# A change to a kernel

A Trainium2 kernel in Tile for eight cores. Each change is traced through the code before it is run; then its result is given, and at the end why.

## The inputs

From the reference program:

~~~python
D_MODEL = 1024
BATCH = 1
SEQ = 2048
DEPTH = 1
GRID_W = 64
CTX_LEN = 256
HEAD_DIM = 64
ATT_W = D_MODEL // 2
NA_HEADS = ATT_W // HEAD_DIM
NA_ROWS_MAX = 8
NA_COLS = 16
NA_QCOLS = 16
SG_W = D_MODEL // 4
SG_GROUPS = 4
SG_CHUNK = 128
CV_W = D_MODEL // 4
CV_GROUPS = 4
CV_KERNEL = 31
MIX_W = ATT_W + SG_W + CV_W
N_IN = 3 * ATT_W + 2 * SG_W + 2 * CV_W
D_FF = 256 * ((8 * D_MODEL // 3 + 255) // 256)
FFN_KERNEL = 3
EPS = 1e-6
NEG_INF = -1e30
kernel_name = "hybrid_natten_gmlp_conformer_dit"
_drawn_inputs = setup_float32
def setup_float32(seed: int = 0) -> dict:
    key = jax.random.key(0)
    ks = jax.random.split(key, 24)
    D = D_MODEL
    def n(k, shape, s):
        return jax.random.normal(k, shape, jnp.float32) * s
    return {
        "x": n(ks[0], (BATCH, SEQ, D), 1.0),
        "c": n(ks[1], (BATCH, D), 1.0),
        "ctx": n(ks[2], (BATCH, CTX_LEN, D), 1.0),
        "c_ctx": n(ks[3], (D,), 1.0),
        "ada_w": n(ks[4], (DEPTH, D, 6 * D), 0.5 * D ** -0.5),
        "ada_b": n(ks[5], (DEPTH, 6 * D), 0.02),
        "norm1_g": 1.0 + n(ks[6], (DEPTH, D), 0.05),
        "w_in": n(ks[7], (DEPTH, D, N_IN), D ** -0.5),
        "na_rpb": n(ks[8], (DEPTH, NA_HEADS, 2 * NA_ROWS_MAX - 1, 2 * NA_COLS - 1), 0.5),
        "sg_norm_g": 1.0 + n(ks[9], (DEPTH, SG_W), 0.05),
        "sg_norm_b": n(ks[10], (DEPTH, SG_W), 0.02),
        "sg_w": n(ks[11], (DEPTH, SG_GROUPS, SG_CHUNK, SG_CHUNK), SG_CHUNK ** -0.5),
        "sg_b": 1.0 + n(ks[12], (DEPTH, SG_GROUPS, SG_CHUNK), 0.1),
        "cv_w": n(ks[13], (DEPTH, CV_KERNEL, CV_W), CV_KERNEL ** -0.5),
        "cv_b": n(ks[14], (DEPTH, CV_W), 0.02),
        "cv_norm_g": 1.0 + n(ks[15], (DEPTH, CV_W), 0.05),
        "cv_norm_b": n(ks[16], (DEPTH, CV_W), 0.02),
        "w_out": n(ks[17], (DEPTH, MIX_W, D), MIX_W ** -0.5),
        "norm2_g": 1.0 + n(ks[18], (DEPTH, D), 0.05),
        "ffn_w_up": n(ks[19], (DEPTH, D, 2 * D_FF), D ** -0.5),
        "ffn_conv_w": n(ks[20], (DEPTH, FFN_KERNEL, D_FF), FFN_KERNEL ** -0.5),
        "ffn_conv_b": n(ks[21], (DEPTH, D_FF), 0.02),
        "ffn_w_down": n(ks[22], (DEPTH, D_FF, D), D_FF ** -0.5),
        "final_norm_g": 1.0 + n(ks[23], (D,), 0.05),
    }
def setup_float32(seed=0):
    import zlib
    import numpy as np
    out = dict(_drawn_inputs(seed))
    spreads = {}
    factors = {'ctx': 3.263,
     'norm1_g': 4.757,
     'na_rpb': 7.868,
     'sg_norm_g': 8.0,
     'sg_norm_b': 22.964,
     'sg_b': 5.053,
     'cv_b': 48.034,
     'cv_norm_g': 51.378,
     'cv_norm_b': 174.631,
     'norm2_g': 3.609,
     'ffn_conv_b': 26.999}
    for name, (base, spread) in spreads.items():
        noise = np.random.default_rng([zlib.crc32(name.encode()), seed]).standard_normal(out[name].shape)
        drawn = base * np.exp(spread * noise) if base else spread * noise
        out[name] = __import__('jax').numpy.asarray(drawn.astype(out[name].dtype))
    for name, factor in factors.items():
        out[name] = (out[name] * factor).astype(out[name].dtype)
    return out
def setup_inputs():
    return {k: jnp.asarray(v).astype(jnp.bfloat16) for k, v in setup_float32(0).items()}
~~~

## The kernel

This version passes the check below. Parts that the changes do not touch are left out, as marked.

~~~python
import contextlib
import numpy as np
import ml_dtypes
import concourse.bass as bass
import concourse.tile as tile
from concourse import mybir
from concourse.libnrt import (
    PhysicalAddress,
    get_dma_mask_from_physical,
    logical_to_physical_core_id,
)
F32 = mybir.dt.float32
BF = mybir.dt.bfloat16
ACT = mybir.ActivationFunctionType
ALU = mybir.AluOpType
AX = mybir.AxisListType
ALL = ("core_a", "core_b", "hbm")
NC8 = [list(range(8))]
HS = 664
def input_shard_spec():
    return {
        "ctx": (None, ALL, None),
    }
def _mask_table():
    m = np.zeros((8, 4, 32, 2, 12, 40), np.float32)
    for core in range(8):
        for rq in range(4):
            sr = min(max(4 * core + rq - 4, 0), 24)
            for half in range(2):
                for cq in range(32):
                    sc = min(max(half * 32 + cq - 8, 0), 48)
                    kr = 4 * core - 4 + np.arange(12)[:, None]
                    kc = 24 * half + np.arange(40)[None, :]
                    ok = (kr >= sr) & (kr < sr + 8) & (kc >= sc) & (kc < sc + 16)
                    m[core, rq, cq, half] = np.where(ok, 0.0, 1e30)
    return m.reshape(8, 128, 960).astype(ml_dtypes.bfloat16)
def _edge_table():
    e = np.ones((8, 128, 2), np.float32)
    e[0, :, 0] = 0.0
    e[7, :, 1] = 0.0
    return e
def _peer(arm, r):
    base = arm.logical - arm.logical % 8
    ph = logical_to_physical_core_id(base + r, arm.node_id_4, trn_type="TRN2")
    return PhysicalAddress.from_phys(ph, node_id=arm.node_id_4), get_dma_mask_from_physical(
        arm.pa.phys, ph
    )
def _pick(mask, n):
    es = [e for e in range(16) if mask >> e & 1][:n]
    assert len(es) == n, (hex(mask), n)
    return sum(1 << e for e in es)
def _two_masks(m1, m2):
    if bin(m1).count("1") <= bin(m2).count("1"):
        a = _pick(m1, 8)
        b = _pick(m2 & ~a, 8)
    else:
        b = _pick(m2, 8)
        a = _pick(m1 & ~b, 8)
    return a, b
LAT = {("pe", "dve"): 0.2, ("pe", "act"): 0.2, ("dve", "dve"): 0.12, ("act", "act"): 0.1}
class Sched:
    def __init__(self):
        self.t = {}
    def add(self, name, eng, dur, deps, prio, emit, alloc=None, until=(), ready=0.0):
        self.t[name] = (eng, dur, deps, prio, emit, alloc, until, ready)
    def order(self, prio=lambda n, p: p, caps=(("pT", 2), ("a", 1))):
        caps = dict(caps)
        end, free = {}, {}
        hist = {tag: [] for tag in caps}
        left, seq = dict(self.t), []
        ndep = {n: len(v[2]) for n, v in left.items()}
        users = {}
        for n, v in left.items():
            for d in v[2]:
                users.setdefault(d, []).append(n)
        avail = {n for n in left if not ndep[n]}
        base = {n: left[n][7] for n in avail}
        while left:
            best = {}
            for n in avail:
                eng, dur, deps, p, emit, alloc, until, ready = left[n]
                e = max(base[n], free.get(eng, 0.0))
                if alloc:
                    h = hist[alloc]
                    if len(h) >= caps[alloc]:
                        old = h[len(h) - caps[alloc]]
                        if any(u not in end for u in old):
                            continue
                        e = max(e, max(end[u] for u in old) + 0.1)
                best.setdefault(eng, []).append((e, -prio(n, p), n))
            assert best, ("stuck", sorted(left))
            pick = None
            for eng, c in best.items():
                m = min(x[0] for x in c)
                x = min((x for x in c if x[0] <= m + 0.02), key=lambda x: x[1:])
                if pick is None or x[0] < pick[0]:
                    pick = x
            e, _, n = pick
            eng, dur, deps, p, emit, alloc, until, ready = left.pop(n)
            avail.remove(n)
            end[n] = free[eng] = e + dur
            if alloc:
                hist[alloc].append(until)
            seq.append((e, n))
            for u in users.get(n, ()):
                ndep[u] -= 1
                if not ndep[u]:
                    avail.add(u)
                    ue = left[u][0]
                    base[u] = max(
                        [left[u][7]]
                        + [end[d] + (LAT.get((self.t[d][0], ue), 0.1)) for d in left[u][2]]
                    )
        return seq, end
    def run(self):
        for _, n in self.order()[0]:
            self.t[n][4]()
BIAS1, VL, ADA2, WG = 3.0, 3.0, 0.0, 0.0
ACT_CP = (1, 4, 7, 10, 13)
def kernel(tc, ins, outs):
    nc = tc.nc
    sp, act, dve, pool, pe = nc.sync, nc.scalar, nc.vector, nc.gpsimd, nc.tensor
    out = outs[0]
    x2d = ins["x"][0]
    ENG = mybir.EngineType
    mask_d = nc.inline_tensor(_mask_table(), name="mask_tab")
    edge_d = nc.inline_tensor(_edge_table(), name="edge_tab")
    ident_d = nc.inline_tensor(np.eye(128).astype(ml_dtypes.bfloat16), name="ident_tab")
    tab_d = nc.dram_tensor("rpb_tab", [32 * (8 * HS + 1)], BF)
    vd = nc.dram_tensor("v_rows", [768, 520], BF)
    outbuf = nc.dram_tensor("outbuf", [8, 256, 1024], BF)
    es = contextlib.ExitStack()
    with es:
        es.enter_context(tc.manual_schedule(engines={ENG.Pool, ENG.SP}))
        cp = es.enter_context(tc.sbuf_pool(name="const", bufs=1))
        AR = es.enter_context(tc.sbuf_pool(name="arena", bufs=1))
        tp = es.enter_context(tc.sbuf_pool(name="tmp", bufs=2))
        class Region:
            def __init__(self, base, size):
                self.cur, self.end = base, base + size
            def tile(self, shape, dt=BF, name="t"):
                n = int(np.prod(shape[1:])) * mybir.dt.size(dt)
                n = (n + 31) // 32 * 32
                off = self.cur
                self.cur += n
                assert self.cur <= self.end, (name, self.cur, self.end)
                return AR.tile(shape, dt, name=name, offset=off)
        def tmp(n=256, dt=F32):
            return tp.tile([128, 288], F32, tag="f", name="ftmp", bufs=6)[:, 0:n]
        K = 1024
        w_in = Region(0, 40 * K).tile([128, 8, 2560], BF, name="w_in")
        w_out = Region(40 * K, 16 * K).tile([128, 8, 1024], BF, name="w_out")
        diag = Region(64 * K, 16 * K).tile([128, 62, 128], BF, name="diag")
        ada2 = Region(80 * K, 8 * K).tile([128, 8, 512], BF, name="ada2")
        EA = Region(88 * K, 20 * K)
        A = Region(108 * K, 40 * K)
        mod_a1 = cp.tile([128, 8, 4], F32, name="mod_a1")
        mod_a2 = cp.tile([128, 8, 4], F32, name="mod_a2")
        kvc = cp.tile([128, 8, 8, 32], BF, name="kvc")
        kall = cp.tile([128, 3, 4, 256], BF, name="kall")
        eprev = cp.tile([128, 8], BF, name="eprev")
        enext = cp.tile([128, 8], BF, name="enext")
        cc = es.enter_context(
            tc.collective(
                replica_groups=NC8,
                shared_outs=[
                    mod_a1[:], mod_a2[:], kvc[:], kall[:], vd[:, :], eprev[:], enext[:],
                    outbuf[:, :, :],
# ... lines 169 to 174 left out
        rowsc = cp.tile([16, 128], BF, name="rowsc")
        rows0 = cp.tile([64, 128], BF, name="rows0")
        ident = cp.tile([128, 128], BF, name="ident")
# ... lines 178 to 180 left out
        xs = EA.tile([128, 2, 1024], BF, name="xs")
        xh = EA.tile([64, 1024], BF, name="xh")
        ada1 = EA.tile([128, 8, 256], BF, name="ada1")
        ada_src = ins["ada_w"][0].rearrange("(k p) c -> p k c", p=128)
        def load_x(j):
            sp.dma_start(out=xs[:, j, :], in_=x2d[bass.ds(spid * 256 + 128 * j, 128), :])
        def load_ada1(k):
            sp.dma_start(out=ada1[:, k : k + 4], in_=ada_src[:, k : k + 4, bass.ds(spid * 256, 256)])
# ... lines 189 to 198 left out
        rows2 = cp.tile([62, 128], BF, name="rows2")
        sp.dma_start(out=rows2[:], in_=ins["cv_w"][0].rearrange("k (a b) -> (k a) b", b=128))
        tb = A.tile([8, HS], BF, name="tb")
# ... lines 202 to 206 left out
        def load_win(lo):
            for k in range(8):
                sp.dma_start(out=w_in[:, k, lo : lo + 512], in_=win_src[:, k, lo : lo + 512])
        load_win(512)
        dve.tensor_scalar(out=tb[:], in0=tb[:], scalar1=-1.0, scalar2=None, op0=ALU.mult)
        sp.dma_start(
            out=bass.AP(tab_d, 0, [[HS, 8], [8 * HS + 1, 32], [1, HS]]),
# ... lines 214 to 216 left out
        mask = A.tile([128, 2, 480], BF, name="mask")
# ... lines 218 to 221 left out
        biash = [A.tile([128, 8, 736], BF, name=f"bias{i}") for i in range(2)]
        def load_bias(half):
            for rq in range(4):
                off = 32 + (3 - rq) * 40 + (7 if half else 15)
                sp.dma_start(
                    out=biash[half][
                        rq * 32 : rq * 32 + 32, :, half * 256 : half * 256 + 480
                    ],
                    in_=bass.AP(tab_d, off, [[8 * HS, 32], [HS, 8], [1, 480]]),
                )
# ... lines 232 to 234 left out
        rows1 = cp.tile([102, 128], BF, name="rows1")
# ... lines 236 to 243 left out
        sgw = A.tile([128, 4, 128], BF, name="sgw")
        sp.dma_start(out=sgw[:], in_=ins["sg_w"][0].rearrange("g p q -> p g q"))
        sng = A.tile([128, 256], BF, name="sng")
        snb = A.tile([128, 256], BF, name="snb")
        sp.dma_start(out=sng[:], in_=ins["sg_norm_g"][0:1, :].partition_broadcast(128))
        sp.dma_start(out=snb[:], in_=ins["sg_norm_b"][0:1, :].partition_broadcast(128))
        edge = cp.tile([128, 2], F32, name="edge")
        sp.dma_start(out=edge[:], in_=edge_d[bass.ds(spid, 1), :, :].rearrange("o p c -> (o p) c"))
        eps = cp.tile([128, 1], F32, name="eps")
        dve.memset(eps[:], 1e-6)
        junk = cp.tile([128, 1], F32, name="junk")
        act.activation(junk[:], eps[:], ACT.Tanh)
        ones = cp.tile([128, 128], BF, name="ones")
        dve.memset(ones[:], 1.0)
        bd = cp.tile([128, 128], BF, name="bd")
# ... lines 259 to 261 left out
        cen = cp.tile([128, 128], BF, name="cen")
        dve.tensor_tensor(out=cen[:], in0=ident[:], in1=bd[:], op=ALU.subtract)
        nhalf = cp.tile([128, 1], F32, name="nhalf")
        dve.memset(nhalf[:], -0.5)
        onesf = cp.tile([128, 128], F32, name="onesf")
        dve.memset(onesf[:], 1.0)
        bd2 = cp.tile([128, 2], BF, name="bd2")
# ... lines 269 to 271 left out
        ss = cp.tile([128, 3], F32, name="ss")
# ... lines 273 to 275 left out
        def mm_tile(shape, dt=F32, name="mm"):
            return ps.tile(shape, dt, tag="a", name=name, bufs=8)
        colsc = cp.tile([128, 16], F32, name="colsc")
# ... lines 279 to 281 left out
        th = cp.tile([128, 16], F32, name="th")
# ... lines 283 to 286 left out
        cs = cp.tile([128, 8, 2], BF, name="cs")
        dve.tensor_scalar(
            out=cs[:].rearrange("p k s -> p s k"),
            in0=th[:].rearrange("p (s k) -> p s k", s=2),
            scalar1=0.5, scalar2=None, op0=ALU.mult,
        )
        pm = mm_tile([128, 4])
# ... lines 294 to 299 left out
        mm1 = cp.tile([128, 4], F32, name="mm1")
        dve.tensor_copy(out=mm1[:], in_=pm[:])
        identf = cp.tile([128, 128], F32, name="identf")
        dve.tensor_copy(out=identf[:], in_=ident[:])
        xsq = EA.tile([128, 1024], BF, name="xsq")
        xsq2 = EA.tile([128, 1024], BF, name="xsq2")
# ... lines 306 to 314 left out
        rs1 = cp.tile([128, 3], F32, name="rs1")
        qz = cp.tile([128, 8, 256], BF, name="qz")
# ... lines 317 to 324 left out
        xT = cp.tile([128, 8, 320], BF, name="xT")
# ... lines 326 to 339 left out
        for j in range(3):
            n = 128 if j < 2 else 64
            dg = tmp(128)
            dve.tensor_scalar(
                out=dg, in0=identf[:], scalar1=rs1[:, j : j + 1], scalar2=None, op0=ALU.mult
            )
            pe.matmul(
                prs[:, j * 128 : j * 128 + n], lhsT=onesf[:], rhs=dg[:, 0:n], start=True, stop=True
            )
        RSb = EA.tile([128, 320], BF, name="RSb")
        act.copy(RSb[:], prs[:])
        xnT = EA.tile([128, 8, 320], BF, name="xnT")
# ... lines 352 to 356 left out
        cols0 = cp.tile([128, 64], F32, name="cols0")
# ... lines 358 to 360 left out
        cols2 = cp.tile([128, 62], F32, name="cols2")
        p2 = mm_tile([128, 62], BF)
        pe.transpose(p2[:], rows2[:], ident[0:62, 0:62])
        dve.tensor_scalar(out=cols2[:], in0=p2[:], scalar1=0.5, scalar2=None, op0=ALU.mult)
        mod1 = cp.tile([128, 16, 2], F32, name="mod1")
        dve.tensor_tensor(
# ... lines 367 to 369 left out
        A1 = cp.tile([128, 8, 2], F32, name="A1")
# ... lines 371 to 375 left out
        hT = A.tile([128, 8, 320], BF, name="hT")
# ... lines 377 to 391 left out
        def winmm(p, col, lo, hi):
            for k in range(8):
                pe.matmul(
                    p, lhsT=w_in[:, k, col : col + 128], rhs=hT[:, k, lo:hi],
                    start=(k == 0), stop=(k == 7),
                )
        kvc_m = A.tile([128, 8, 32], BF, name="kvc_m")
# ... lines 399 to 406 left out
        vown = cp.tile([128, 2, 520], BF, name="vown")
# ... lines 408 to 426 left out
        for i in range(62):
            dve.tensor_scalar(
                out=diag[:, i, :], in0=cen[:], scalar1=cols2[:, i : i + 1], scalar2=None,
                op0=ALU.mult,
            )
        def neighbours(sem, to_prev, to_next):
            for arm in tc.SwitchCoreId([ENG.Pool], n=256):
# ... lines 434 to 438 left out
                for m, pa_, lst in ((a, pp, to_prev), (b, pn, to_next)):
                    for src, dst in lst:
                        sub = _pick(m, 8 // len(lst))
                        m &= ~sub
                        trs.append(
                            bass.RemoteDMATransfer(
                                dma_engine_mask=sub, srcs=[src],
# ... lines 446 to 449 left out
        def vdv(i):
            return vd[256 * i : 256 * i + 256, :].rearrange("(j p) f -> p j f", p=128)
        EB = Region(88 * K, 20 * K)
        PTs = [EB.tile([128, 6, 128], BF, name=f"PT{i}") for i in range(3)]
        Pb = [EB.tile([128, 744], BF, name=f"P{i}") for i in range(3)]
        vL = [EB.tile([128, 4, 520], BF, name=f"vL{i}") for i in range(2)]
# ... lines 456 to 470 left out
        def load_v(half):
            for g in range(4):
                sp.dma_start(
                    out=vL[half][0:120, g, :],
                    in_=bass.AP(
                        vd, (192 * g + 24 * half) * 520, [[64 * 520, 3], [520, 40], [1, 520]]
                    ),
                )
        load_v(0)
        load_v(1)
        sgb = A.tile([128, 2, 128], BF, name="sgb")
# ... lines 482 to 492 left out
        def load_up(i):
            w = Region(up_off[i] * K, 8 * K).tile([128, 2, 8, 256], BF, name=f"w_up{i}")
            for s in (1, 0):
                for k in range(0, 8, 2):
                    sp.dma_start(
                        out=w[:, s, k : k + 2],
                        in_=up_src[:, k : k + 2, s * 2816 + i * 256 : s * 2816 + i * 256 + 256],
                    )
            w_up[i] = w
# ... lines 502 to 506 left out
        for t in range(4):
# ... lines 508 to 512 left out
            dve.tensor_scalar(
                out=qv[64:128, 2 * t + 1], in0=pq[64:128], scalar1=-0.125, scalar2=None,
                op0=ALU.mult,
            )
        vc = cp.tile([128, 2, 520], BF, name="vc")
        dve.memset(vc[:], 1.0)
        kc_v = kvc[:].rearrange("p t r c -> p t (r c)")
        uT = A.tile([128, 2, 256], BF, name="uT")
# ... lines 521 to 524 left out
        vn = A.tile([128, 2, 256], BF, name="vn")
        for j in range(2):
# ... lines 527 to 534 left out
            st = tp.tile([128, 6], F32, name="st", bufs=2)
            dve.bn_stats(st[:], gv)
            ag = tp.tile([128, 2], F32, name="ag", bufs=2)
            dve.bn_aggr(ag[:], st[:])
            dve.tensor_scalar(
                out=ag[:, 1:2], in0=ag[:, 1:2], scalar1=1e-6, scalar2=None, op0=ALU.add
            )
            rv = tp.tile([128, 1], F32, name="rv", bufs=2)
            pool.tensor_tensor(out=rv[:], in0=ag[:, 1:2], in1=nhalf[:], op=ALU.pow)
            gb = tp.tile([128, 256], BF, name="gb", bufs=2)
# ... lines 545 to 550 left out
        for half in range(2):
# ... lines 552 to 558 left out
        cols1 = cp.tile([128, 102], F32, name="cols1")
# ... lines 560 to 562 left out
        cvb = cp.tile([128, 2], BF, name="cvb")
        dve.tensor_copy(out=cvb[:], in_=cols1[:, 0:2])
        cvc = cp.tile([128, 2], F32, name="cvc")
        wsT = A.tile([128, 4, 128], BF, name="wsT")
# ... lines 567 to 570 left out
        hc = A.tile([128, 2, 288], BF, name="hc")
# ... lines 572 to 576 left out
        mixT = cp.tile([128, 8, 256], BF, name="mixT")
        yc = EB.tile([128, 2, 256], F32, name="yc")
        ycb = Region(108 * K, K).tile([128, 2, 256], BF, name="ycb")
        rsx = A.tile([128, 2, 4, 64], BF, name="rsx")
        vr = cp.tile([128, 2, 4], F32, name="vr")
        mod2 = cp.tile([128, 32], F32, name="mod2")
        A2 = cp.tile([128, 8], F32, name="A2")
        mm2 = cp.tile([128, 4], F32, name="mm2")
        x1T = Region(148 * K, 8 * K).tile([128, 8, 256], F32, name="x1T")
        sq2 = Region(156 * K, 4 * K).tile([128, 8, 256], BF, name="sq2")
        h2 = Region(160 * K, 5 * K).tile([128, 8, 258], BF, name="h2")
        esrc = cp.tile([128, 2, 8], BF, name="esrc")
        cvh = cp.tile([128, 4], F32, name="cvh")
        dve.tensor_scalar(out=cvh[:], in0=cols1[:, 2:6], scalar1=0.5, scalar2=None, op0=ALU.mult)
        ob_ = {}
        NU = 8
        def rt(shape, dt=F32, name="rt"):
            return ps2.tile(shape, dt, tag="pT", name=name, bufs=2)
        def at(shape, dt=F32, name="at"):
            return ps2.tile(shape, dt, tag="a", name=name, bufs=1)
        def hv(ap, half):
            return ap.rearrange("p (r a c) -> p a r c", a=2, c=32)[:, half]
        def hc_(ap):
            return ap.rearrange("p (r c) -> p r c", c=32)
        L = Sched()
        add = L.add
        def S_(n):
# ... lines 604 to 606 left out
            S = psS.tile([128, 1024], F32, tag="S", name="S", bufs=2)
# ... lines 608 to 616 left out
        def TTR_(n):
            half, h = n // 8, n % 8
            s0_ = 256 if half else 32
            S = ob_["S", n]
            mn = tp.tile([128, 1], F32, name="mn", bufs=4)
            dve.tensor_tensor_reduce(
                out=S[:, s0_ : s0_ + 736], in0=S[:, s0_ : s0_ + 736],
                in1=biash[half][:, h, :], scale=1.0,
                scalar=3e38, op0=ALU.add, op1=ALU.min, accum_out=mn[:],
            )
            ob_["mn", n] = mn
        def EXP_(n):
            s0_ = 256 if n // 8 else 32
            act.activation(
                Pb[n % 3][:, 0:736], ob_.pop(("S", n))[:, s0_ : s0_ + 736], ACT.Exp,
                bias=ob_.pop(("mn", n))[:], scale=-1.0,
            )
        def T_(n):
            P = Pb[n % 3]
            l0, x0 = (256, 0) if n // 8 else (0, 480)
            pT = rt([128, 6, 128], BF, name="pT")
            for i in range(6):
                o = l0 + 120 * i if i < 4 else x0 + 128 * (i - 4)
                pe.transpose(pT[:, i, :], P[:, o : o + 128], ident[:])
            ob_["pT", n] = pT
        def CP_(n, on_act):
            pT = ob_.pop(("pT", n))
            if on_act:
                act.copy(PTs[n % 3][:], pT[:])
            else:
                dve.tensor_copy(out=PTs[n % 3][:], in_=pT[:])
        def PV_(n):
            half, h = n // 8, n % 8
            if h % 4 == 0:
                ob_["oq"] = ps2.tile([128, 4, 65], F32, tag="oq", name="oq", bufs=1)
            oq, PT = ob_["oq"], PTs[n % 3]
            for i in range(6):
                kk = 120 if i < 4 else 128
                vt = vL[half][0:120, i] if i < 4 else vc[:, i - 4]
                pe.matmul(
                    oq[:, h % 4, :], lhsT=PT[0:kk, i, :], rhs=vt[:, h * 65 : h * 65 + 65],
                    start=(i == 0), stop=(i == 5),
                )
        def ATT_(q):
            oq = ob_["oq"]
            att = tp.tile([128, 4, 64], BF, name="att", bufs=2)
            rc = tp.tile([128, 4], F32, name="rc", bufs=2)
            dve.reciprocal(rc[:], oq[:, :, 64])
            dve.tensor_tensor(
                out=att[:], in0=oq[:, :, 0:64], in1=rc[:].unsqueeze(2).broadcast_to([128, 4, 64]),
                op=ALU.mult,
            )
            ob_["att", q] = att
        def PA_(q):
            att = ob_.pop(("att", q))
            pA = rt([128, 2, 128], BF, name="pA")
            for i in range(2):
                pe.transpose(
                    pA[:, i, :], att[:, 2 * i : 2 * i + 2, :].rearrange("p h e -> p (h e)"), ident[:]
                )
            ob_["pA", q] = pA
        def MIX_(q):
            half, t0_ = q // 2, q % 2 * 2
            act.copy(
                mixT[:, t0_ : t0_ + 2, :].rearrange("p t (r c) -> p t r c", c=64)[
                    :, :, :, half * 32 : half * 32 + 32
                ],
                ob_.pop(("pA", q))[:].rearrange("p t (r c) -> p t r c", c=32),
            )
        for h in range(8):
            add(
                f"bias{h}", "pool", 1.04, [], 90 - h,
                lambda h=h: pool.tensor_tensor(
                    out=biash[1][:, h, 256:736], in0=biash[1][:, h, 256:736], in1=mask[:, 1],
                    op=ALU.add,
                ),
                ready=BIAS1,
            )
        for n in range(16):
            add(f"S{n}", "pe", 0.33, [f"E{n-2}"] if n > 1 else [], 100 - n * 0.1, lambda n=n: S_(n))
            add(
                f"R{n}", "dve", 0.85, [f"S{n}"] + ([f"bias{n-8}"] if n > 7 else []), 80 - n * 0.1,
                lambda n=n: TTR_(n),
            )
            add(
                f"E{n}", "act", 0.76, [f"R{n}"] + ([f"T{n-3}"] if n > 2 else []), 85 - n * 0.1,
                lambda n=n: EXP_(n),
            )
            add(
                f"T{n}", "pe", 0.36, [f"E{n}"], 90 - n * 0.1, lambda n=n: T_(n), alloc="pT",
                until=[f"C{n}"],
            )
            on_act = n in ACT_CP
            add(
                f"C{n}", "act" if on_act else "dve", 0.69 if on_act else 0.46,
                [f"T{n}"] + ([f"V{n-3}"] if n > 2 else []), 88 - n * 0.1,
                lambda n=n, a=on_act: CP_(n, a),
            )
            q = n // 4
            add(
                f"V{n}", "pe", 0.19, [f"C{n}"] + ([f"ATT{q-1}"] if n % 4 == 0 and q else []),
                86 - n * 0.1, lambda n=n: PV_(n), ready=VL if n < 8 else VL + 2,
            )
            if n % 4 == 3:
                add(f"ATT{q}", "dve", 0.56, [f"V{n}"], 95, lambda q=q: ATT_(q))
                add(f"PA{q}", "pe", 0.14, [f"ATT{q}"], 95, lambda q=q: PA_(q), alloc="pT", until=[f"MIX{q}"])
                add(f"MIX{q}", "act", 0.27, [f"PA{q}"], 90, lambda q=q: MIX_(q))
        def MM2_(i):
            if i == 0:
                ob_["pm2"] = rt([128, 4], name="pm2")
            for k in range(8):
                pe.matmul(
                    ob_["pm2"][:, i : i + 1], lhsT=ada2[:, k, i * 128 : (i + 1) * 128],
                    rhs=cs[:, k, 0:1], start=(k == 0), stop=(k == 7),
                )
        def MS2_():
            dve.tensor_copy(out=mm2[:], in_=ob_.pop("pm2")[:])
        def MB2_():
            ob_["inc"] = cc.remote_dma_broadcast_einops(
                mod_a2[:], mm2[:], remote_sem=s_m2, repeat="R p c -> S p R c"
            )
        def MF2_():
            dve.tensor_tensor(
                out=mod2[:], in0=mod_a2[:].rearrange("p r c -> p (r c)"), in1=cols0[:, 16:48],
                op=ALU.add,
            )
            dve.scalar_tensor_tensor(
                out=A2[:], in0=mod2[:, 16:24], scalar=1.0, in1=cols0[:, 56:64], op0=ALU.add,
                op1=ALU.mult,
            )
        for i in range(4):
            add(
                f"MM{i}", "pe", 0.21, [f"MM{i-1}"] if i else [], 55, lambda i=i: MM2_(i),
                alloc="pT" if i == 0 else None, until=["MS"], ready=ADA2,
            )
        add("MS", "dve", 0.08, ["MM3"], 70, MS2_)
        add("MB", "pool", 0.3, ["MS"], 95, MB2_)
        add(
            "MW", "pool", 0.1, ["MB", "bias7"], 50,
            lambda: cc.wait_inc(s_m2, ob_["inc"], acquire=[mod_a2[:]]),
        )
        add("MF", "dve", 0.22, ["MW"], 40, MF2_)
        cen_mm = {}
        def G_(t, i):
            if i == 0:
                ob_["pg", t] = at([128, 288], name="pg")
            for k in range(4 * i, 4 * i + 4):
                pe.matmul(
                    ob_["pg", t][:], lhsT=w_in[:, k, 2304 + t * 128 : 2432 + t * 128],
                    rhs=hT[:, k, 0:288], start=(k == 0), stop=(k == 7),
                )
        def GT_(t):
            sg_ = tmp(288)
            act.activation(sg_, ob_.pop(("pg", t))[:], ACT.Tanh, scale=0.5)
            ob_["sg", t] = sg_
        def AA_(t, i):
            if i == 0:
                ob_["pa", t] = at([128, 288], name="pa")
            for k in range(4 * i, 4 * i + 4):
                pe.matmul(
                    ob_["pa", t][:], lhsT=w_in[:, k, 2048 + t * 128 : 2176 + t * 128],
                    rhs=hT[:, k, 0:288], start=(k == 0), stop=(k == 7),
                )
        def HC_(t):
            sg_, pa = ob_.pop(("sg", t)), ob_.pop(("pa", t))
            for lo, hi, o in ((0, 256, 16), (256, 272, 0), (272, 288, 272)):
                dve.scalar_tensor_tensor(
                    out=hc[:, t, o : o + hi - lo], in0=sg_[:, lo:hi], scalar=1.0, in1=pa[:, lo:hi],
                    op0=ALU.add, op1=ALU.mult,
                )
            for o, e in ((0, 0), (272, 1)):
                dve.tensor_scalar(
                    out=hc[:, t, o : o + 16], in0=hc[:, t, o : o + 16], scalar1=edge[:, e : e + 1],
                    scalar2=None, op0=ALU.mult,
                )
        def CV_(t, i0, i1):
            if i0 == 0:
                ob_["cv", t] = at([128, 256], name="cv")
            for i in range(i0, i1):
                pe.matmul(
                    ob_["cv", t][:], lhsT=diag[:, 2 * i + t, :], rhs=hc[:, t, 1 + i : 257 + i],
                    start=(i == 0), stop=(i == 30),
                )
        def CC_():
            ob_["cc"] = rt([128, 2], name="cc")
            pe.matmul(ob_["cc"][:], lhsT=cen[:], rhs=cvb[:], start=True, stop=True)
        def CCE_():
            dve.tensor_copy(out=cvc[:], in_=ob_.pop("cc")[:])
        def YS_(t):
            act.activation(ycb[:, t, :], ob_["cv", t][:], ACT.Square, bias=cvc[:, t : t + 1])
        def YC_(t):
            act.activation(yc[:, t, :], ob_.pop(("cv", t))[:], ACT.Identity, bias=cvc[:, t : t + 1])
        def G2_(t):
            p = ob_["g2", t] = rt([128, 2, 2], name="g2")
            for j in range(2):
                pe.matmul(
                    p[:, j, :], lhsT=ycb[:, t, j * 128 : j * 128 + 128], rhs=bd2[:], start=True,
                    stop=True,
                )
        def G2E_(t):
            dve.tensor_scalar(
                out=vr[:, t, :], in0=ob_.pop(("g2", t))[:].rearrange("p a b -> p (a b)"),
                scalar1=1e-6, scalar2=None, op0=ALU.add,
            )
        def G2P_(t):
            pool.tensor_tensor(
                out=vr[:, t, :], in0=vr[:, t, :], in1=nhalf[:].broadcast_to([128, 4]), op=ALU.pow
            )
            pool.tensor_copy(
                out=rsx[:, t], in_=vr[:, t, :].unsqueeze(2).broadcast_to([128, 4, 64])
            )
        def G3_(t):
            p = ob_["g3", t] = rt([128, 2, 128], name="g3")
            rv_ = rsx[:, t].rearrange("p (a g) e -> p a (g e)", g=2)
            for a in range(2):
                pe.matmul(p[:, a, :], lhsT=rv_[:, a, :], rhs=ident[:], start=True, stop=True)
        def G3E_(t):
            dve.tensor_tensor(
                out=yc[:, t, :], in0=yc[:, t, :],
                in1=ob_.pop(("g3", t))[:].rearrange("p a c -> p (a c)"), op=ALU.mult,
            )
        def G3P_(t):
            pool.tensor_scalar(
                out=yc[:, t, :], in0=yc[:, t, :], scalar1=cvh[:, t : 1 + t],
                scalar2=cvh[:, 2 + t : 3 + t], op0=ALU.mult, op1=ALU.add,
            )
        def G3T_(t):
            act.activation(ycb[:, t, :], yc[:, t, :], ACT.Tanh)
        def G3F_(t):
            dve.scalar_tensor_tensor(
                out=mixT[:, 6 + t, :], in0=ycb[:, t, :], scalar=1.0, in1=yc[:, t, :], op0=ALU.add,
                op1=ALU.mult,
            )
        for t in range(2):
            for i in range(2):
                pre = [f"G{t}_0"] if i else ([f"cv0_{NCV-1}"] if False else [])
                add(
                    f"G{t}_{i}", "pe", 0.6, pre, 60 - t, lambda t=t, i=i: G_(t, i),
                    alloc="a" if i == 0 else None, until=[f"GT{t}"], ready=WG,
                )
                add(
                    f"A{t}_{i}", "pe", 0.6, [f"A{t}_0"] if i else [f"G{t}_1"], 59.5 - t,
                    lambda t=t, i=i: AA_(t, i), alloc="a" if i == 0 else None, until=[f"HC{t}"],
                )
            add(f"GT{t}", "act", 0.3, [f"G{t}_1"], 87, lambda t=t: GT_(t))
            add(f"HC{t}", "dve", 0.85, [f"A{t}_1", f"GT{t}"], 82, lambda t=t: HC_(t))
            cuts = list(range(0, 31, 2)) + [31]
            nc_ = len(cuts) - 1
            for i in range(nc_):
                pre = [f"cv{t}_{i-1}"] if i else [f"HC{t}"]
                add(
                    f"cv{t}_{i}", "pe", 0.132 * (cuts[i + 1] - cuts[i]), pre, 40 - t,
                    lambda t=t, a=cuts[i], b=cuts[i + 1]: CV_(t, a, b),
                    alloc="a" if i == 0 else None, until=[f"YC{t}"],
                )
            add(f"YS{t}", "act", 0.36, [f"cv{t}_{nc_-1}", "CCE"], 86, lambda t=t: YS_(t))
            add(f"YC{t}", "act", 0.36, [f"YS{t}"], 86, lambda t=t: YC_(t))
            add(f"G2_{t}", "pe", 0.05, [f"YS{t}"], 89, lambda t=t: G2_(t), alloc="pT", until=[f"G2E{t}"])
            add(f"G2E{t}", "dve", 0.08, [f"G2_{t}"], 85, lambda t=t: G2E_(t))
            add(f"G2P{t}", "pool", 1.45, [f"G2E{t}"], 95, lambda t=t: G2P_(t))
            add(f"G3_{t}", "pe", 0.15, [f"G2P{t}"], 89, lambda t=t: G3_(t), alloc="pT", until=[f"G3E{t}"])
            add(f"G3E{t}", "dve", 0.35, [f"G3_{t}", f"YC{t}"], 84, lambda t=t: G3E_(t))
            add(f"G3P{t}", "pool", 0.55, [f"G3E{t}"], 95, lambda t=t: G3P_(t))
            add(f"G3T{t}", "act", 0.32, [f"G3P{t}"], 84, lambda t=t: G3T_(t))
            add(f"G3F{t}", "dve", 0.35, [f"G3T{t}"], 81, lambda t=t: G3F_(t))
        add("CC", "pe", 0.03, [], 50, CC_, alloc="pT", until=["CCE"])
        add("CCE", "dve", 0.08, ["CC"], 60, CCE_)
        def SG_(t):
            p = ob_["sgp", t] = rt([128, 2, 128], name="sgp")
            for j in range(2):
                for g in range(2):
                    pe.matmul(
                        p[g * 64 : g * 64 + 64, j, :],
                        lhsT=vn[:, j, (2 * t + g) * 64 : (2 * t + g) * 64 + 64],
                        rhs=wsT[:, 2 * t + g, :], start=True, stop=True,
                    )
        def SE_(t):
            mx = ob_["mx", t] = tmp()
            dve.tensor_tensor(
                out=mx.rearrange("p (a b) -> p a b", a=2), in0=ob_.pop(("sgp", t))[:],
                in1=sgb[:, t, :].unsqueeze(1).broadcast_to([128, 2, 128]), op=ALU.add,
            )
        def SP_(t):
            pool.tensor_tensor(
                out=mixT[:, 4 + t, :], in0=ob_.pop(("mx", t)), in1=uT[:, t, :], op=ALU.mult
            )
        for t in range(2):
            add(
                f"SG{t}", "pe", 0.25, [], 35 - t, lambda t=t: SG_(t), alloc="pT", until=[f"SE{t}"],
                ready=10,
            )
            add(f"SE{t}", "dve", 0.35, [f"SG{t}"], 70, lambda t=t: SE_(t))
            add(f"SP{t}", "pool", 0.63, [f"SE{t}"], 40, lambda t=t: SP_(t))
        def W_(half, t):
            p = ob_["W", half, t] = rt([128, 128], name="W")
            for n, k in enumerate((4, 5, 6, 7, 0, 1, 2, 3)):
                pe.matmul(
                    p[:], lhsT=w_out[:, k, t * 128 : t * 128 + 128], rhs=hv(mixT[:, k, :], half),
                    start=(n == 0), stop=(n == 7),
                )
        def X_(half, t):
            dve.scalar_tensor_tensor(
                out=hv(x1T[:, t, :], half), in0=hc_(ob_.pop(("W", half, t))[:]),
                scalar=mod2[:, t : t + 1], in1=hv(xT[:, t, 0:256], half), op0=ALU.mult, op1=ALU.add,
            )
        def Q_(half, t):
            act.activation(
                hc_(sq2[:, t, half * 128 : half * 128 + 128]), hv(x1T[:, t, :], half), ACT.Square
            )
        def N_(half):
            p = ob_["N", half] = at([128, 1], name="N2")
            for t in range(8):
                pe.matmul(
                    p[:], lhsT=sq2[:, t, half * 128 : half * 128 + 128], rhs=ones[:, 0:1],
                    start=(t == 0), stop=(t == 7),
                )
        def NV_(half):
            v2 = ob_["v2", half] = tp.tile([128, 1], F32, name="v2", bufs=2)
            dve.tensor_scalar(
                out=v2[:], in0=ob_.pop(("N", half))[:], scalar1=1.0 / 1024, scalar2=1e-6,
                op0=ALU.mult, op1=ALU.add,
            )
        def NP_(half):
            v2 = ob_["v2", half]
            pool.tensor_tensor(out=v2[:], in0=v2[:], in1=nhalf[:], op=ALU.pow)
        def ND_(half):
            dg = ob_["dg", half] = tmp(128)
            dve.tensor_scalar(
                out=dg, in0=identf[:], scalar1=ob_["v2", half][:], scalar2=None, op0=ALU.mult
            )
        def NR_(half):
            rs2 = ob_["rs2", half] = at([128, 128], name="R2")
            pe.matmul(rs2[:], lhsT=onesf[:], rhs=ob_["dg", half], start=True, stop=True)
        def HT_(half, t):
            ht = ob_["ht", half, t] = tmp(128)
            dve.scalar_tensor_tensor(
                out=hc_(ht), in0=hv(x1T[:, t, :], half), scalar=A2[:, t : t + 1],
                in1=hc_(ob_["rs2", half][:]), op0=ALU.mult, op1=ALU.mult,
            )
        def H2_(half, t):
            act.activation(
                hv(h2[:, t, 1:257], half), hc_(ob_.pop(("ht", half, t))), ACT.Identity,
                bias=mod2[:, 8 + t : 9 + t],
            )
        def ES_(half):
            dve.tensor_copy(out=esrc[:, half, :], in_=h2[:, :, 256 if half else 1])
        def u_tile(shape, name):
            return ob_["psU"].tile(shape, F32, tag="U", name=name, bufs=4)
        def U_(half, f):
            if (half, f) == (0, 0):
                pSx.close()
                ob_["psU"] = es.enter_context(tc.psum_pool(name="psU", bufs=4, reuse_waits="tile"))
            if half == 0 and f % 2 == 0:
                ob_["U", f // 2] = u_tile([128, 2, 256], "Ub")
            for k in range(8):
                pe.matmul(
                    hv(ob_["U", f // 2][:, f % 2, :], half),
                    lhsT=w_up[f // 2][:, 1, k, (f % 2) * 128 : (f % 2) * 128 + 128],
                    rhs=hv(h2[:, k, 1:257], half), start=(k == 0), stop=(k == 7),
                )
        for half in range(2):
            mixd = [f"MIX{2*half}", f"MIX{2*half+1}", "SP0", "SP1", "G3F0", "G3F1"]
            for t in range(8):
                add(
                    f"W{half}{t}", "pe", 0.48, mixd, 34 - 10 * half - t * 0.1,
                    lambda half=half, t=t: W_(half, t), alloc="pT", until=[f"X{half}{t}"],
                )
                add(
                    f"X{half}{t}", "dve", 0.27, [f"W{half}{t}", "MF"], 76, lambda half=half, t=t: X_(half, t)
                )
                add(f"Q{half}{t}", "act", 0.2, [f"X{half}{t}"], 70, lambda half=half, t=t: Q_(half, t))
            add(
                f"N{half}", "pe", 0.18, [f"Q{half}{t}" for t in range(8)], 83,
                lambda half=half: N_(half), alloc="a", until=[f"NV{half}"],
            )
            add(f"NV{half}", "dve", 0.08, [f"N{half}"], 83, lambda half=half: NV_(half))
            add(f"NP{half}", "pool", 0.52, [f"NV{half}"], 95, lambda half=half: NP_(half))
            add(f"ND{half}", "dve", 0.2, [f"NP{half}"], 83, lambda half=half: ND_(half))
            add(
                f"NR{half}", "pe", 0.26, [f"ND{half}"], 88, lambda half=half: NR_(half), alloc="a",
                until=[f"HT{half}7"],
            )
            for t in range(8):
                add(f"HT{half}{t}", "dve", 0.27, [f"NR{half}"] + ([f"HT{half}{t-1}"] if t else []), 77, lambda half=half, t=t: HT_(half, t))
                add(f"H{half}{t}", "act", 0.3, [f"HT{half}{t}"] + (["SILU"] if half else []), 71, lambda half=half, t=t: H2_(half, t))
            add(f"ES{half}", "dve", 0.08, [f"H{half}{t}" for t in range(8)], 90, lambda half=half: ES_(half))
            for f in range(NU):
                pre = [f"H{half}{t}" for t in range(8)] + [f"E15"]
                if half or f:
                    pre.append(f"U{half}{f-1}" if f else f"U0{NU-1}")
                add(f"U{half}{f}", "pe", 0.46, pre, 15 - 5 * half - f * 0.1, lambda half=half, f=f: U_(half, f))
        add(
            "SILU", "act", 1.4, ["E15", "G3T0", "G3T1"] + [f"H0{t}" for t in range(8)], 60,
            lambda: act.activation(junk[:], eps[:], ACT.Silu),
        )
        dn_src = ins["ffn_w_down"][0].rearrange("(f p) c -> p f c", p=128)
        w_dn = {}
        def load_dn(i, reg):
            w = reg.tile([128, 2, 1024], BF, name=f"w_dn{i}")
            for f in range(2):
                sp.dma_start(out=w[:, f, :], in_=dn_src[:, 2 * i + f, :])
            w_dn[i] = w
        mtx = tc.manual_schedule(engines={ENG.PE, ENG.DVE, ENG.Activation, ENG.Pool, ENG.SP})
        mtx.__enter__()
        add("LU", "sp", 0.1, ["A1_1"], 10, lambda: [load_up(i) for i in range(1, 6)])
        add("LV", "sp", 0.1, ["LU", "cv1_15"], 10, lambda: [load_up(i) for i in range(6, 9)])
        L.run()
        for i in range(9, 11):
            load_up(i)
        Breg = Region(88 * K, 60 * K)
        hff = Breg.tile([128, 22, 256], BF, name="hff")
        for i in range(11):
            load_dn(i, Breg)
        neighbours(s_e, [(esrc[:, 0, :], enext[:])], [(esrc[:, 1, :], eprev[:])])
        cc.wait_inc(s_e, 16, acquire=[eprev[:], enext[:]])
        Ub = [ob_["U", i] for i in range(4)]
        gtags = [("pT", 2), ("pT", 2), ("oq", 1), ("a", 1)]
        Gs = {}
        def gate(f, lo, hi):
            w, cw = w_up[f // 2], (f % 2) * 128
            if f not in Gs:
                tg, nb = gtags[f % 4]
                Gs[f] = ps2.tile([128, 258], F32, tag=tg, name="G", bufs=nb)
            G = Gs[f]
            o, r = (G[:, lo:hi], h2[:, :, lo:hi]) if lo < hi else (
                G[:, 0:258:257], h2[:, :, 0:258:257]
            )
            for k in range(8):
                pe.matmul(
                    o, lhsT=w[:, 0, k, cw : cw + 128], rhs=r[:, k, :], start=(k == 0), stop=(k == 7)
                )
        tq = {}
        def ffn_a(f):
            G = Gs.pop(f)
# ... lines 1051 to 1062 left out
        def ffn_b(f):
            s0 = tmp()
            act.activation(s0, tq.pop(f), ACT.Silu)
            dve.tensor_tensor(out=hff[:, f, :], in0=Uf[f], in1=s0, op=ALU.mult)
        Uf = {f: Ub[f // 2][:, f % 2, :] for f in range(NU)}
        gate(0, 1, 257)
        gate(1, 1, 257)
        dve.tensor_scalar(
            out=h2[:, :, 0], in0=eprev[:], scalar1=edge[:, 0:1], scalar2=None, op0=ALU.mult
        )
        dve.tensor_scalar(
            out=h2[:, :, 257], in0=enext[:], scalar1=edge[:, 1:2], scalar2=None, op0=ALU.mult
        )
        gate(0, 0, 0)
        gate(1, 0, 0)
        LAG = 10
# ... lines 1079 to 1100 left out
        obs = [
            Region(156 * K, 2 * K).tile([128, 1024], BF, name="ob0"),
            Region(158 * K, 2 * K).tile([128, 1024], BF, name="ob1"),
            Region(4 * K, 2 * K).tile([128, 1024], BF, name="ob2"),
# ... lines 1105 to 1108 left out
        def down(q, t, lo, hi):
            o, n = parts[q]
            if lo == 0:
                Ds[q, t] = u_tile([128, 128], "D")[:, 0:n]
            for f in range(lo, hi):
                pe.matmul(
                    Ds[q, t], lhsT=w_dn[f // 2][:, f % 2, t * 128 : t * 128 + 128],
                    rhs=hff[:, f, o : o + n], start=(f == 0), stop=(f == 21),
                )
        def post_a(q, t):
# ... lines 1119 to 1126 left out
            sqo = reg.tile([128, 128], BF, name="sqo")
            xg = reg.tile([128, 128], BF, name="xg")
            act.activation(sqo[:, 0:n], x2, ACT.Square)
            dve.tensor_scalar(
                out=xg[:, 0:n], in0=x2, scalar1=cols1[:, 94 + t : 95 + t], scalar2=None,
                op0=ALU.mult,
            )
            Ds[q, t] = (sqo, xg)
        def post_b(q, t):
            o, n = parts[q]
            if t == 0:
                if q % 2 == 0:
                    Q[q] = [ps2.tile([128, 512], BF, tag="pT", name="pt", bufs=2) for _ in range(2)]
                else:
                    pt = ps2.tile([128, 1024], BF, tag="a", name="pt", bufs=1)
                    Q[q] = [pt[:, 0:512], pt[:, 512:1024]]
                Q[q].append(ps2.tile([128, 1], F32, tag="oq", name="pss", bufs=1))
            sqo, xg = Ds.pop((q, t))
            pt = Q[q][t // 4]
            pss = Q[q][2]
# ... lines 1147 to 1152 left out
        def finish(q):
            o, n = parts[q]
            pt0, pt1, pss = Q.pop(q)
            ob = obs[q]
            rso = tp.tile([128, 1], F32, name="rso", bufs=2)
            act.activation(rso[0:n], pss[0:n], ACT.Sqrt, bias=eps[0:n], scale=1.0 / 1024)
            dve.reciprocal(rso[0:n], rso[0:n])
            dve.tensor_scalar(
                out=ob[0:n, 0:512], in0=pt0[0:n, :], scalar1=rso[0:n], scalar2=None, op0=ALU.mult
            )
            act.activation(ob[0:n, 512:1024], pt1[0:n, :], ACT.Copy, scale=rso[0:n])
# ... lines 1164 to 1195 left out
        for q in range(3):
            for t in range(3 if q == 0 else 0, 8):
                down(q, t, 0, 22)
                post_a(q, t)
                todo.append((q, t))
                while len(todo) > 2:
                    post_b(*todo.pop(0))
        for it in todo:
            post_b(*it)
        mtx.__exit__(None, None, None)
~~~

## The check

Each version is built for the chip and then run in the instruction-level simulator with its race detector on. The run must end, and the outputs must be finite and agree with the reference within bounds. A version can fail by a data race, a semaphore race, a deadlock, NaN or inf, wrong values, a read of memory that it has not written, or a refusal by the build. The simulator fills memory that was never written with NaN and refuses most reads of bytes that still belong to an earlier tile. Tile gives a tile its slot at its first write; tiles of one tag take their slots in the order in which the code first writes them, while other ready work may be reordered; a deadlock over slots is found when the kernel is built.

## Change 1, to the kernel above

~~~diff
--- before.py
+++ after.py
@@ -57,66 +57,39 @@
         b = _pick(m2, 8)
         a = _pick(m1 & ~b, 8)
     return a, b
-LAT = {("pe", "dve"): 0.2, ("pe", "act"): 0.2, ("dve", "dve"): 0.12, ("act", "act"): 0.1}
 class Sched:
     def __init__(self):
         self.t = {}
-    def add(self, name, eng, dur, deps, prio, emit, alloc=None, until=(), ready=0.0):
-        self.t[name] = (eng, dur, deps, prio, emit, alloc, until, ready)
-    def order(self, prio=lambda n, p: p, caps=(("pT", 2), ("a", 1))):
-        caps = dict(caps)
-        end, free = {}, {}
-        hist = {tag: [] for tag in caps}
-        left, seq = dict(self.t), []
-        ndep = {n: len(v[2]) for n, v in left.items()}
-        users = {}
-        for n, v in left.items():
-            for d in v[2]:
-                users.setdefault(d, []).append(n)
-        avail = {n for n in left if not ndep[n]}
-        base = {n: left[n][7] for n in avail}
-        while left:
-            best = {}
-            for n in avail:
-                eng, dur, deps, p, emit, alloc, until, ready = left[n]
-                e = max(base[n], free.get(eng, 0.0))
-                if alloc:
-                    h = hist[alloc]
-                    if len(h) >= caps[alloc]:
-                        old = h[len(h) - caps[alloc]]
-                        if any(u not in end for u in old):
-                            continue
-                        e = max(e, max(end[u] for u in old) + 0.1)
-                best.setdefault(eng, []).append((e, -prio(n, p), n))
-            assert best, ("stuck", sorted(left))
-            pick = None
-            for eng, c in best.items():
-                m = min(x[0] for x in c)
-                x = min((x for x in c if x[0] <= m + 0.02), key=lambda x: x[1:])
-                if pick is None or x[0] < pick[0]:
-                    pick = x
-            e, _, n = pick
-            eng, dur, deps, p, emit, alloc, until, ready = left.pop(n)
-            avail.remove(n)
-            end[n] = free[eng] = e + dur
-            if alloc:
-                hist[alloc].append(until)
-            seq.append((e, n))
-            for u in users.get(n, ()):
-                ndep[u] -= 1
-                if not ndep[u]:
-                    avail.add(u)
-                    ue = left[u][0]
-                    base[u] = max(
-                        [left[u][7]]
-                        + [end[d] + (LAT.get((self.t[d][0], ue), 0.1)) for d in left[u][2]]
-                    )
-        return seq, end
+    def add(self, name, eng, dur, deps, prio, emit, **kw):
+        self.t[name] = (deps, emit)
     def run(self):
-        for _, n in self.order()[0]:
-            self.t[n][4]()
-BIAS1, VL, ADA2, WG = 3.0, 3.0, 0.0, 0.0
-ACT_CP = (1, 4, 7, 10, 13)
+        order = ORDER.split()
+        assert sorted(order) == sorted(self.t)
+        done = set()
+        for n in order:
+            deps, emit = self.t[n]
+            assert done.issuperset(deps), (n, deps)
+            emit()
+            done.add(n)
+BIAS1 = VL = ADA2 = WG = 0.0
+ACT_CP = (2, 4, 5, 6, 8, 9, 10, 11)
+ORDER = (
+    "G0_0 S0 G0_1 R0 CC S1 GT0 MM0 CCE E0 R1 A0_0 MM1 A0_1 bias2 E1 T0 HC0 S3 bias5 MM2 S2 R3 "
+    "MM3 G1_0 bias7 MS C0 E3 T1 G1_1 R2 bias6 T3 GT1 C1 S5 E2 bias4 A1_0 R5 V0 A1_1 bias1 C3 T2 "
+    "LU HC1 S4 C2 bias3 V3 V1 R4 cv0_0 E5 SG0 bias0 cv0_1 SE0 V2 E4 cv0_2 ATT0 SG1 cv0_3 SP0 "
+    "SE1 PA0 cv0_4 MIX0 MB T4 SP1 cv0_5 C4 S6 MW cv0_6 MF T5 R6 cv0_7 C5 V4 S7 cv0_8 E6 R7 V5 "
+    "cv0_9 cv0_10 S8 E7 cv0_11 R8 T6 S9 C6 cv0_12 R9 T7 E8 cv0_13 V6 C7 cv0_14 E9 S10 cv0_15 V7 "
+    "R10 T8 YS0 S11 YC0 T9 ATT1 C8 cv1_0 R11 cv1_1 C9 PA1 cv1_2 V8 E10 cv1_3 G2_0 V9 cv1_4 G2E0 "
+    "G2P0 MIX1 S12 E11 cv1_5 R12 T10 cv1_6 C10 T11 cv1_7 S13 E12 cv1_8 R13 G3_0 cv1_9 C11 S14 "
+    "cv1_10 G3E0 E13 V10 R14 cv1_11 G3P0 V11 cv1_12 G3T0 T13 ATT2 E14 S15 C13 cv1_13 PA2 R15 "
+    "cv1_14 MIX2 T14 cv1_15 T12 C14 LV YS1 V13 G3F0 E15 G2_1 V14 G2E1 C12 G2P1 YC1 T15 V12 C15 "
+    "G3_1 V15 G3E1 ATT3 G3P1 PA3 G3T1 MIX3 G3F1 W01 W00 X01 W04 Q01 X00 W03 Q00 X04 W07 Q04 X03 "
+    "Q03 W05 X07 W02 Q07 X05 W06 Q05 X02 W12 Q02 X06 Q06 W10 X12 N0 Q12 W11 X10 NV0 Q10 NP0 W16 "
+    "X11 W14 Q11 ND0 X16 NR0 Q16 X14 W17 HT00 Q14 W13 H00 HT01 X17 H01 HT02 W15 Q17 X13 H02 "
+    "HT03 Q13 X15 H03 HT04 Q15 H04 HT05 H05 HT06 H06 HT07 N1 H07 NV1 SILU U00 ES0 NP1 U01 ND1 "
+    "NR1 U02 HT10 U03 H10 HT11 H11 HT12 U04 H12 HT13 U05 H13 HT14 H14 HT15 U06 H15 HT16 U07 H16 "
+    "HT17 H17 ES1 U10 U11 U12 U13 U14 U15 U16 U17 "
+)
 def kernel(tc, ins, outs):
     nc = tc.nc
     sp, act, dve, pool, pe = nc.sync, nc.scalar, nc.vector, nc.gpsimd, nc.tensor
~~~

### Trace

1. Hunks in order.
   - `LAT` is deleted.
   - `Sched.add` now keeps only `(deps, emit)` and swallows `alloc`, `until` and `ready` in `**kw`.
   - `order()` with its caps on tags `pT` and `a` is deleted.
   - `run` emits from a fixed `ORDER`, asserting the name set and that each step's deps came earlier.
   - `BIAS1` and `VL` become 0.0.
   - `ACT_CP` moves copies C2, C4, C5, C6, C8 to C11 to ScalarE.
   - Buffers touched through the order: tags `S` (2), `pT` (2), `a` (1), `oq` (1), `f` (6), and fixed tiles `Pb`, `PTs`.

2. `add` callers pass `alloc=`, `until=`, `ready=` by keyword, which `**kw` accepts. `on_act` feeds both the dropped engine name and `CP_`. `act.copy(PTs..., pT[:])` is a ScalarE read of PSUM into SBUF, which the Trainium skill's PSUM page allows at any dtype. The printed code uses `LAT` only inside the deleted `order`.

3. Does dropping the `pT` cap let an allocation precede its release? Here it is enough that each allocation follows the release of the one two places earlier.
   - First trips: CC, MM0, T0 (CCE came before), T1 (MS before), T3 (C0 before), T2 (C1 before), SG0 (C3), SG1 (C2), PA0 (SE0), T4 (SE1), T5 (MIX0).
   - Middle: T6 (C4), T7 (C5), T8 (C6), T9 (C7), PA1 (C8), G2_0 (C9), T10 (MIX1), T11 (G2E0), G3_0 (C10), T13 (C11), PA2 (G3E0), T14 (C13), T12 (MIX2), G2_1 (C14).
   - Late: T15 follows C12, G3_1 follows G2E1, PA3 follows C15, W01 follows G3E1, W00 follows MIX3.
   - W's: W04 follows X01, W03 follows X00, and so on to W17 after X16, W13 after X14, W15 after X17.
   
   Every such release is emitted before its allocation, so there is no slot cycle here.

4. Tag `a`, one slot: G0, then A0 after GT0, G1 after HC0, A1 after GT1, cv0 after HC1, cv1 after YC0, N0 after YC1, NR0 after NV0, N1 after HT07, NR1 after NV1. All are in order.

5. Tag `S`, two slots, with S3 emitted before S2 and S5 before S4. S3 takes its slot after E0, S2 after E1, S5 after E3, S4 after E2, S6 after E5, S7 after E4; from S8 to S15 each follows E of two earlier. `ob_["S", n]` is keyed by n, so swapping causes no mix-up. `U00` closes `pSx` after E15, by its dep. The `mn` tiles (4) are keyed too, and few are live.

6. Fixed tiles under reordering. `E{n}` depends on `T{n-3}` and `C{n}` on `V{n-3}`, so `Pb[n % 3]` and `PTs[n % 3]` are not overwritten before use: E15 follows T12, C12 follows V9, C13 follows V10, C14 follows V11, C15 follows V12. The `done.issuperset(deps)` assert holds these.

7. `oq` is not keyed by n. `PV_` says `if h % 4 == 0: ob_["oq"] = ps2.tile(...)` and otherwise takes whatever `ob_["oq"]` holds. The add lists only `[f"C{n}"]` for n % 4 != 0, so nothing forces V13 after V12. Is the head always first in its quarter?
   - Quarter 0: `V0 ... V3 V1 ... V2 ... ATT0`. V0 allocates; V3, V1, V2 fill slices 3, 1, 2; ATT0 comes after all four although its only dep is V3. Each `start=True` clears bits, not data, and each six-matmul group is closed before the next, so swapped slices in one bank stay intact.
   - Quarter 1: `V4 V5 V6 V7 ATT1`, with V4 after ATT0. In order.
   - Quarter 2: `V8 V9 V10 V11 ATT2`. In order.
   - Quarter 3: `ATT2 ... C13 ... C14 LV YS1 V13 G3F0 E15 G2_1 V14 G2E1 C12 ... T15 V12 C15 G3_1 V15 G3E1 ATT3`. Here V13 and V14 precede V12.

8. Follow quarter 3. At V13, n = 13, h = 5, h % 4 = 1, no allocation: `ob_["oq"]` is still the tile made at V8. V13 writes slice 1 of that older tile, legally after ATT2 read it. V14 (h = 6) writes slice 2 of the same older tile. V12 (h = 4) then calls `ps2.tile(..., tag="oq", bufs=1)`: a new tile, with its first write at slice 0. It takes the single slot after the old tile's last accessors, all already emitted, so no deadlock arises. V15 writes slice 3.

9. ATT3 takes the new tile and runs `dve.reciprocal(rc[:], oq[:, :, 64])` over all four slices. Slices 1 and 2 of the new tile have no writer: their bytes belong to the previous `oq` tile. Physically the single slot may still contain the sums of V13 and V14, but the check refuses most reads of bytes that still belong to an earlier tile. Could the assert catch this beforehand? Deps of V13 are `["C13"]`, V14 `["C14"]`, V12 `["C12", "ATT2"]`, V15 `["C15"]`, ATT3 `["V15"]`: all satisfied, so the order is emitted unchanged.

10. Remaining places. Pool issues all eight biases before MW; R8 follows bias0 and R15 follows bias7. MB follows MS, MW follows MB, MF follows MW. `f` tiles: GT0/HC0, GT1/HC1, SE/SP pairs, then ND and HT with H close behind, within six. LU follows A1_1 and LV follows cv1_15, as the deps require. `up_off` is left out, so its regions are not judged. The left-out parts of `post_a`, `post_b`, `ffn_a`, `finish` and `neighbours` do not bear on `oq` before ATT3.

11. Weighing: slot orders for `pT`, `a` and `S` close, so the build should get through. The one fault is certain on every schedule, since the Python order itself binds V13 and V14 to the wrong tile object. It should be met at ATT3's reciprocal as a read of unwritten slices that still hold another tile's data; the values themselves might even be right, so wrong numbers rank behind the refusal.

Verdict before the run: it reads memory that it has not written, or goes out of bounds (chance of passing: 4 in 100).

### Result

The version read memory that it had not written, or went out of bounds.

~~~text
concourse.bass_interp.WorkerFailure: Worker process crashed during simulation: 1 (exit code 1), 2 (exit code 1), 3 (exit code 1), 4 (exit code 1), 5 (exit code 1), 6 (exit code 1), 7 (exit code 1), 8 (exit code 1)
Worker 1 raised RuntimeError: Attempt to read data for psum tensor oq_1668 (id: 80) accessed memory that's potentially conflicting with
- oq_1468 (line 624, id: 65)
(The other workers' errors are in this exception's `raised`, and on stderr.)
~~~

## Trying a fix

Steps 7 to 9 found it. `oq_1468`, likely V8's tile, still owns slices 1 and 2 when ATT3 reads `oq_1668`, likely V12's. A repair needs one tile per quarter, made by whichever head comes first; the deps should say so. `ORDER` then stays.

~~~diff
--- before.py
+++ after.py
@@ -621,7 +621,7 @@
         def PV_(n):
             half, h = n // 8, n % 8
-            if h % 4 == 0:
-                ob_["oq"] = ps2.tile([128, 4, 65], F32, tag="oq", name="oq", bufs=1)
-            oq, PT = ob_["oq"], PTs[n % 3]
+            if ("oq", n // 4) not in ob_:
+                ob_["oq", n // 4] = ps2.tile([128, 4, 65], F32, tag="oq", name="oq", bufs=1)
+            oq, PT = ob_["oq", n // 4], PTs[n % 3]
             for i in range(6):
                 kk = 120 if i < 4 else 128
@@ -632,5 +632,5 @@
                 )
         def ATT_(q):
-            oq = ob_["oq"]
+            oq = ob_["oq", q]
             att = tp.tile([128, 4, 64], BF, name="att", bufs=2)
             rc = tp.tile([128, 4], F32, name="rc", bufs=2)
@@ -688,9 +688,9 @@
             q = n // 4
             add(
-                f"V{n}", "pe", 0.19, [f"C{n}"] + ([f"ATT{q-1}"] if n % 4 == 0 and q else []),
+                f"V{n}", "pe", 0.19, [f"C{n}"] + ([f"ATT{q-1}"] if q else []),
                 86 - n * 0.1, lambda n=n: PV_(n), ready=VL if n < 8 else VL + 2,
             )
             if n % 4 == 3:
-                add(f"ATT{q}", "dve", 0.56, [f"V{n}"], 95, lambda q=q: ATT_(q))
+                add(f"ATT{q}", "dve", 0.56, [f"V{m}" for m in range(n - 3, n + 1)], 95, lambda q=q: ATT_(q))
                 add(f"PA{q}", "pe", 0.14, [f"ATT{q}"], 95, lambda q=q: PA_(q), alloc="pT", until=[f"MIX{q}"])
                 add(f"MIX{q}", "act", 0.27, [f"PA{q}"], 90, lambda q=q: MIX_(q))
~~~

V13 now makes the tile of quarter 3 after ATT2, and V14, V12 and V15 fill its other slices before ATT3. The single `oq` slot changes hands four times, each time after the previous ATT, so no slot cycle arises. The added deps all hold in `ORDER`, so the assert passes. The remaining risk is a second fault past ATT3, in the left-out `S_` lines or in the later regions; the printed code shows none. Chance of passing: 90 in 100.

The patched version passed the check.

The pass confirms that one tile per quarter ends the refusal, with `ORDER` and `ACT_CP` kept. The patched program emits the same writes and reads of the one `oq` slot in the same order, so on a chip it likely does what the failing version did; the patch mends which tile owns those bytes. It does not prove the added dependencies: `run` only asserts them, so they change no emission, and no run tested them alone. The forecast's "changes hands four times" is wrong for the attention quarters: their four tiles take the `oq` slot in turn, which makes three handovers between quarters. It gives up nothing of the change, and was not run on a chip.

## Why change 1 failed

The deciding rule, that most reads of bytes still belonging to an earlier tile are refused, comes from the check and the message. In the passing kernel `PV_` had the same unguarded line; only the order that `order()` computed from priorities and estimated times kept the allocating head first in each quarter.

Likely only the checker objects. The code gives both tiles one slot and one shape, and the Trainium skill's PSUM page says a first matmul clears bits, not data, so the sums of `V13` and `V14` stay. The tensor-engine page has matmuls finish in program order. Not run on a chip.

The trace in hindsight. The forecast was right, and steps 7 to 9 decided it. One clause of step 1 is false: C4 and C10 were already on ScalarE, so the new `ACT_CP` moves only C2, C5, C6, C8, C9 and C11 there and sends C1, C7 and C13 to VectorE; the fault does not turn on it. The slot orders for `pT`, `a` and `S`, recounted against `ORDER`, hold. Step 10 leaves `up_off` unjudged, and step 5 rests on `S_`, printed only in part. The failing run said nothing about the code after `ATT3`; the patched version, with the same `ORDER`, ran through it and passed.

To carry over. When a fixed or reordered emission list replaces a computed one, check every emitter that allocates on a condition and stores the tile under a key without its step number: either the emitted order must put the allocating step first among its users (a listed dependency lets the assert check that), or whichever user comes first must allocate under a key of the group.
